# A change to a kernel

A Trainium2 kernel in raw Bass. Each change is traced through the code before it is run; then its result is given, and at the end why.

## The inputs

From the reference program:

~~~python
D_MODEL = 1024
BATCH = 1
SEQ = 256
DEPTH = 2
N_META = 16
ATT_BLOCK = 128
ATT_HEADS = 16
ATT_HEAD_DIM = 64
DN_HEADS = 8
DN_HEAD_DIM = 128
DN_CONV = 4
DN_CHUNK = 64
FFN_DIM = 2816
FFN_CONV = 3
N_ATTN_LAYERS = (DEPTH + 1) // 2
N_DN_LAYERS = DEPTH // 2
ATT_HD = ATT_HEADS * ATT_HEAD_DIM
DN_HD = DN_HEADS * DN_HEAD_DIM
ATT_IN = 4 * ATT_HD + ATT_HEADS
DN_IN = 4 * DN_HD + 2 * DN_HEADS
EPS = 1e-6
NEG = -1e30
N_A = DEPTH // 2
N_B = DEPTH - N_A
H_A = 16
NOPE_A = 64
ROPE_A = 32
V_A = 64
Q_LORA = 768
KV_LORA = 256
WIDTH_A = H_A * V_A
QBLOCK = 128
H_B = 16
HD_B = 64
WIDTH_B = H_B * HD_B
MOBA_BLOCK = 256
MOBA_TOPK = 3
QCHUNK = 8
THETA = 10000.0
LN_EPS = 1e-5
RMS_EPS = 1e-6
ALPHA = (2 * DEPTH) ** 0.25
BETA = (8 * DEPTH) ** (-0.25)
_drawn_inputs = setup_inputs
def setup_inputs(seed=0):
    out = dict(first_inputs(seed))
    for name, value in second_inputs(seed + 1).items():
        if name != "x":
            out[name + "_2"] = value
    return out
def setup_inputs(seed=0):
    import zlib
    import numpy as np
    out = dict(_drawn_inputs(seed))
    spreads = {}
    factors = {'mla_q_norm_2': 8.0, 'mla_kv_norm_2': 8.0}
    for name, (base, spread) in spreads.items():
        noise = np.random.default_rng([zlib.crc32(name.encode()), seed]).standard_normal(out[name].shape)
        drawn = base * np.exp(spread * noise) if base else spread * noise
        out[name] = __import__('jax').numpy.asarray(drawn.astype(out[name].dtype))
    for name, factor in factors.items():
        out[name] = (out[name] * factor).astype(out[name].dtype)
    return out
~~~

## The kernel

This version passes the check below. Parts that the changes do not touch are left out, as marked.

~~~python
from contextlib import ExitStack
import numpy as np
import concourse.bass as bass
from concourse import mybir
F32 = mybir.dt.float32
F32R = mybir.dt.float32r
ALU = mybir.AluOpType
ACT = mybir.ActivationFunctionType
AX = mybir.AxisListType.X
P = 128
D = 1024
KT = D // P
# ... lines 13 to 19 left out
DNH = 8
C = 96
NC = 3
TP = C * NC
PAD = TP - T
SLOTS = 3
LEVELS = 5
# ... lines 27 to 38 left out
def tables():
# ... lines 40 to 76 left out
    lev = [((j // (2 * b) == i // (2 * b)) & (i % (2 * b) < b) & (j % (2 * b) >= b)) * 1.0
           for b in (BASE << n for n in range(LEVELS - 1))]
# ... lines 79 to 134 left out
        before = self.base + self.n
# ... lines 136 to 143 left out
def build(nc, x, table, params, w, out):
# ... lines 145 to 151 left out
    with ctx:
# ... lines 153 to 257 left out
        d_in = put("d_in", [DNH, TP], C)
# ... lines 259 to 296 left out
        dn = {n: sem("dn_" + n) for n in (
            "tap", "conv", "sq", "ssq", "root", "inv", "gate", "bq", "bk", "row", "diff", "kn", "qn", "vt", "vt_out",
            "kk", "qq", "kt", "kt_out", "dec", "erow", "at", "qk", "qd", "raw", "negexp", "fixed", "two", "rows", "bg", "bgt",
            "pair", "clear", "x", "x_out", "dd", "d", "t", "d_in", "ks", "r", "u", "u_out", "o", "o_out", "s_up", "s_new",
# ... lines 301 to 1205 left out
        def ffn_dve(dve, st, f):
            o0 = 0 if f == 0 else META
            def step(u, r):
# ... lines 1209 to 1211 left out
                for back in (1, 2):
                    lo = max(o0, back)
                    for half, y in ((0, g_y), (1, u_y)):
                        ins = nc.vector.scalar_tensor_tensor(y[:, r, lo:T], bank[2 * r + half][:, lo - back:T - back],
                                                             conv_w(f, j, half, 2 - back), y[:, r, lo:T], ALU.mult, ALU.add)
                        if back == 1:
# ... lines 1218 to 1220 left out
                    if back == 1:
# ... lines 1222 to 1254 left out
        def dn_pe(pe):
# ... lines 1256 to 1287 left out
                        spread_decay(0)
                    if d == DNH - 2 and which == 3:
                        pe.wait_ge(dn["bgt_out"], 1)
                    feature(d, which)
                    if d and which < 2:
                        head_sum(d - 1, which)
                    if d == DNH - 2 and which == 0:
                        turn_gates()
            def spread_norm(h):
                if h == 0:
                    pe.wait_ge(dn["inv"], 1)
                    pe.wait_ge(dn["rows"], 3)
                wait(pe, dn["qn"], h)
                wait(pe, dn["kn"], h)
                nc.tensor.matmul(bank[1][:, 0:T], sel_r[:, DNH + h, :], inv_r[:, 0, :], start=True, stop=True).then_inc(dn["bk"], 1)
                nc.tensor.matmul(bank[0][:, 0:T], sel_r[:, h, :], inv_r[:, 0, :], start=True, stop=True).then_inc(dn["bq"], 1)
            def spread_decay(h):
                if h == 0:
                    pe.wait_ge(dn["rows"], 3)
                    pe.wait_ge(dn["fixed"], 2)
                wait(pe, dn["dec"], h)
                gc_of = sum_gc_r[:, 0:C]
                nc.tensor.matmul(bank[5][0:C, 0:TP], gc_of, rows_d[:, h, :], start=True, stop=False)
                for c in range(NC):
                    cc = slice(c * C, (c + 1) * C)
                    nc.tensor.matmul(bank[5][0:C, cc], rows_d[:, h, cc], gc_neg_r[:], start=False, stop=False)
                nc.tensor.matmul(bank[5][0:C, 0:TP], ident_r[:], later_r[:], start=False, stop=True).then_inc(dn["diff"], 1)
                wait(pe, dn["erow"], h)
                nc.tensor.matmul(bank[4][:, 0:TP], sum_gc_r, rows_d[:, h, :], start=True, stop=True).then_inc(dn["row"], 1)
            def turn_values(h):
                wait(pe, dn["vt_out"], h - 1)
                if h == DNH - 1:
                    pe.wait_ge(dn["v_last"], 1)
                for c in range(NC):
                    mm = nc.tensor.transpose(bank[6 + h % 2][0:C, c * P:(c + 1) * P], v_all[:, h, c * C:(c + 1) * C], ident)
                mm.then_inc(dn["vt"], 1)
            def prepare(h):
                pe.wait_ge(dn["kn"], h + 1)
                pe.wait_ge(dn["qn"], h + 1)
                if h == 0:
                    pe.wait_ge(dn["conv"], 3 * DNH)
                    pe.wait_ge(dn["root"], 1)
                wait(pe, dn["at"], h)
                wait(pe, dn["qk"], h)
                for c in range(NC):
                    cc = slice(c * C, (c + 1) * C)
                    mm = nc.tensor.matmul(kq_psum[:, c, 0:2 * C], kn_all[:, h, cc], kq_all[:, h, :, cc], start=True, stop=True)
                mm.then_inc(dn["kk"], 1)
                wait(pe, dn["kt_out"], NC * h)
                for c in range(NC):
                    mm = nc.tensor.transpose(bank[2][0:C, c * P:(c + 1) * P], kn_all[:, h, c * C:(c + 1) * C], ident)
                mm.then_inc(dn["kt"], 1)
            def compact(h):
                pe.wait_ge(dn["pair"], h + 1)
                if h == 0:
                    pe.wait_ge(dn["gate"], DNH)
                for c in range(NC):
                    n = (h * NC + c) * BASE
                    mm = nc.tensor.matmul(bank[3][0:C, n:n + BASE], x_st[:, h % 4, c * C:(c + 1) * C], tb("own_place"),
                                          start=True, stop=True)
                mm.then_inc(dn["block"], 1)
            small_pe(pe, "w_beta_a", bank[3][:, 0:T], 64)
            for d in range(DNH):
                project(d)
            spread_norm(0)
            for h in range(DNH):
                if h + 1 < DNH:
                    spread_norm(h + 1)
                    spread_decay(h + 1)
                prepare(h)
                if h:
                    compact(h - 1)
            pe.wait_ge(dn["kt_out"], NC * DNH)
            pe.wait_ge(dn["at"], DNH)
            pe.wait_ge(dn["qk"], DNH)
            compact(DNH - 1)
            pe.wait_ge(dn["low"], 1)
            pe.wait_ge(dn["from"], 16)
            for k in range(BASE - 1, 0, -1):
                nc.tensor.matmul(bank[ROW_BANK[k - 1]][0:C, 0:DNH * NC * k], row_from[:, (k - 1) * C:k * C],
# ... lines 1368 to 1374 stand in the diff
                    mm = nc.tensor.matmul(left(bank[n % 2][0:C, cc], n // DNH), a_tr[:, n % DNH, cc],
                                          left(d_in[:, n % DNH, cc], n // DNH), start=True, stop=True)
# ... lines 1377 to 1383 stand in the diff
                                          right(d_tr[:, n % DNH, cc], n // DNH), start=True, stop=True)
                mm.then_inc(dn["dd"], 1)
            def turn(n):
                pe.wait_ge(dn["d"], n + 1)
                wait(pe, dn["d_in"], n - 1)
                for c in range(NC):
                    cc = slice(c * C, (c + 1) * C)
# ... lines 1391 to 1404 stand in the diff
                pe.wait_ge(dn["osq"], hd + 1)
                if hd == 0:
                    pe.wait_ge(dn["s_new"], 2 * DNH)
                n_t = width(TAIL)
                for g in range(GROUPS):
                    at = TAIL[0] + g * n_t
                    mm = nc.tensor.matmul(bank[6][ROW * g:ROW * (g + 1), 0:n_t], tb("two_of")[:, ROW - hd:2 * ROW - hd],
                                          sq[:, hd % 2, at:at + n_t], start=hd == 0, stop=hd == DNH - 1)
                mm.then_inc(dn["osum"], 1)
            for c in range(NC):
                cc = slice(c * C, (c + 1) * C)
                def first_half(hd):
                    g = c * DNH + hd
                    if c:
                        pe.wait_ge(dn["s_new"], g - DNH + 1)
                        wait(pe, dn["r"], g - 1 - DNH)
                        nc.tensor.matmul(bank[hd % 2][0:C, 0:P], kn_all[:, hd, cc], s_t[:, hd, :], start=True,
                                         stop=True).then_inc(dn["ks"], 1)
                def second_half(hd):
                    g = c * DNH + hd
                    if c:
                        pe.wait_ge(dn["r"], g + 1 - DNH)
                        rhs = r_st[:, hd % 2, :]
                    else:
                        rhs = vb_all[:, hd, 0, :]
                        if hd == 0:
                            pe.wait_ge(dn["d"], LEVELS * DNH)
                            pe.wait_ge(dn["vt_out"], DNH)
                    wait(pe, dn["u_out"], g - 1)
                    nc.tensor.matmul(bank[2 + hd % 2][0:C, 0:P], d_tr[:, hd, cc], rhs, start=True, stop=True).then_inc(dn["u"], 1)
                def third(hd):
                    g = c * DNH + hd
                    pe.wait_ge(dn["u_out"], g + 1)
                    wait(pe, dn["o_out"], g - 1)
                    if c:
                        nc.tensor.matmul(bank[4 + hd % 2][:, 0:C], s_t[:, hd, :], qd_all[:, hd, cc], start=True, stop=False)
                    nc.tensor.matmul(bank[4 + hd % 2][:, 0:C], u_st[:, hd % 2, :], qk_all[:, hd, cc], start=c == 0,
                                     stop=True).then_inc(dn["o"], 1)
                    if c < NC - 1:
                        wait(pe, dn["s_new"], g - 1)
                        nc.tensor.matmul(bank[6 + hd % 2][:, 0:P], kd_all[:, hd, c, :], u_st[:, hd % 2, :], start=True,
                                         stop=True).then_inc(dn["s_up"], 1)
                for hd in range(DNH + (2 if c < NC - 1 else 4)):
                    if hd < DNH:
                        first_half(hd)
                    if 0 <= hd - 1 < DNH:
                        second_half(hd - 1)
                    if 0 <= hd - 2 < DNH:
                        third(hd - 2)
                    if c == NC - 1 and hd >= 4:
                        squares(hd - 4)
            def spread_o(hd):
                n_t, (b0, at) = width(TAIL), O_SPREAD[hd]
                for g in range(GROUPS):
                    r = slice(ROW * g, ROW * (g + 1))
                    mm = nc.tensor.matmul(bank[b0 + g][:, at:at + n_t], tb("row_to")[r, hd * P:(hd + 1) * P], rstd[r, 0:n_t],
                                          start=True, stop=True)
                mm.then_inc(dn["ospread"], 1)
            keep_clock(8)
            pe.wait_ge(dn["oinv"], 1)
            for hd in range(DNH):
                spread_o(hd)
            for k in range(KT - 2):
                pe.wait_ge(dn["olo"], k + 1)
                for j in range(4):
                    out_part(pe, "w_dn_out", "post2", o_op, TAIL, None, False, j, [k])
            pe.wait_ge(dn["olo"], KT)
            for j in range(4):
                out_part(pe, "w_dn_out", "post2", o_op, TAIL, None, False, j, [KT - 2, KT - 1])
            def add(j):
                out_add(pe, "w_dn_out", "post2", TAIL, False, j)
            add(0)
            out_part(pe, "w_dn_out", "post2", o_op, TAIL, None, False, 4, range(KT))
            add(1)
            add(2)
            out_part(pe, "w_dn_out", "post2", o_op, TAIL, None, False, 5, range(KT))
            add(3)
            add(4)
            out_part(pe, "w_dn_out", "post2", o_op, TAIL, None, False, 6, range(KT))
            add(5)
# ... lines 1485 to 1490 left out
        def dn_act(act, st):
# ... lines 1492 to 1603 left out
            for n in range((LEVELS - 1) * DNH):
                act.wait_ge(dn["t"], n + 1)
                src, dst = by_chunk(bank[4 + n % 2][0:C, 0:TP]), by_chunk((d_in if n >= DNH else d_tr)[:, n % DNH, :])
                if n >= DNH:
                    src, dst = lower(src, n // DNH), lower(dst, n // DNH)
                nc.scalar.activation(dst, src, ACT.Copy).then_inc(dn["d_in"], 1)
# ... lines 1610 to 1640 left out
        def dn_dve(dve, st):
# ... lines 1642 to 1646 left out
            def conv(d, which, y):
                dve.wait_ge(dn["tap"], 3 * d + which + 1)
                for back in (1, 2, 3):
                    ins = nc.vector.scalar_tensor_tensor(y[:, d, PAD + back:TP], dn_bank(d, which)[:, 0:T - back],
                                                         dn_conv_w(d, which, 3 - back), y[:, d, PAD + back:TP], ALU.mult, ALU.add)
                    if back < 3:
# ... lines 1653 to 1674 left out
                st.settle()
                st(nc.vector.tensor_scalar(g_pad[bb, PAD:TP], sd_c[bb], neg_a[bb], None, ALU.mult))
                st.settle()
                for c in range(NC):
                    cc = slice(c * C, (c + 1) * C)
                    ins = nc.vector.tensor_tensor_scan(bg[bb, cc], one_row[bb, 0:C], g_pad[bb, cc], 0.0, ALU.mult, ALU.add)
                    st(ins) if c < NC - 1 else ins.then_inc(dn["bg"], 1)
            def two_parts():
                dve.wait_ge(dn["bg"], 2)
                st.settle()
                st(nc.vector.tensor_copy(rows_d[0:64, 0, :], bg[0:64]))
                st.settle()
                st(nc.vector.tensor_copy(bg_two[0:64], rows_d[0:64, 0, :].bitcast(F32)))
                st(nc.vector.tensor_tensor(bg_two[64:128], bg[0:64], rows_d[0:64, 0, :].bitcast(F32), ALU.subtract))
            def own_rows():
                st.settle()
                nc.vector.tensor_tensor(rows_d[:], bg_two[:].unsqueeze(1).to_broadcast([P, DNH, TP]),
                                        tb("own_head").unsqueeze(2).to_broadcast([P, DNH, TP]), ALU.mult).then_inc(dn["rows"], 1)
            def selectors(half):
                rows = slice(DNH * half, DNH * (half + 1))
                nc.vector.tensor_tensor(sel_r[:, rows, :], ones.unsqueeze(1).to_broadcast([P, DNH, P]),
                                        tb("own_half")[:, rows].unsqueeze(2).to_broadcast([P, DNH, P]), ALU.mult).then_inc(dn["rows"], 1)
            def inverses():
                n_t = width(FULL)
                high, both = inv_r[:, 1, 0:n_t], inv_r[:, 1, n_t:2 * n_t]
                dve.wait_ge(dn["root"], 1)
                st(nc.vector.reciprocal(rstd[:, 0:n_t], root[:, 0:n_t]))
                st.settle()
                st(nc.vector.tensor_copy(high, rstd[:, 0:n_t]))
                st.settle()
                st(nc.vector.scalar_tensor_tensor(both, high.bitcast(F32), tb("minus_low"), rstd[:, 0:n_t], ALU.mult, ALU.add))
                st.settle()
                nc.vector.tensor_tensor(grouped(inv_r[:, 0, :]), both.bitcast(F32).unsqueeze(1).to_broadcast([P, GROUPS, n_t]),
                                        tb("own_group").unsqueeze(2).to_broadcast([P, GROUPS, n_t]), ALU.mult).then_inc(dn["inv"], 1)
            def gate_factors():
                dve.wait_ge(dn["eg"], 1)
                st(nc.vector.tensor_scalar(nbz[:], eg_t[:], -1.0, None, ALU.mult))
            def normalise(h):
                dve.wait_ge(dn["bk"], h + 1)
                nc.vector.tensor_tensor(kn_all[:, h, PAD:TP], kn_all[:, h, PAD:TP], bank[1][:, 0:T], ALU.mult).then_inc(dn["kn"], 1)
                dve.wait_ge(dn["bq"], h + 1)
                nc.vector.scalar_tensor_tensor(qd_all[:, h, PAD:TP], qd_all[:, h, PAD:TP], P ** -0.5, bank[0][:, 0:T],
                                               ALU.mult, ALU.mult).then_inc(dn["qn"], 1)
            def prep(h):
                dve.wait_ge(dn["kk"], h + 1)
                dve.wait_ge(dn["dec"], h + 1)
                dve.wait_ge(dn["bgt_out"], 1)
                for c in range(NC):
                    cc = slice(c * C, (c + 1) * C)
                    ins = nc.vector.scalar_tensor_tensor(a_tr[:, h, cc], kq_psum[:, c, 0:C], bg_t[:, c, h:h + 1], dec[:, h % 2, cc],
                                                         ALU.mult, ALU.mult)
                    st(ins) if c < NC - 1 else ins.then_inc(dn["at"], 1)
                dve.wait_ge(dn["erow"], h + 1)
                dve.wait_ge(dn["qn"], h + 1)
                nc.vector.tensor_tensor(qd_all[:, h, :], qd_all[:, h, :], e_row[:, h % 2, :], ALU.mult).then_inc(dn["qd"], 1)
                nc.vector.tensor_tensor(by_chunk(qk_all[:, h, :]), kq_psum[:, :, C:2 * C], by_chunk(dec[:, h % 2, :]), ALU.mult).then_inc(dn["qk"], 1)
            for d in range(DNH):
                project(d)
                if d == 3:
                    gates()
                if d == 4:
                    two_parts()
                if d == 5:
                    own_rows()
                if d in (1, 2):
                    selectors(d - 1)
            normalise(0)
            for h in range(DNH):
                if h + 1 < DNH:
                    normalise(h + 1)
                prep(h)
            st.settle()
            dve.wait_ge(dn["kt_out"], NC * DNH)
            gate_factors()
            dve.wait_ge(dn["unit"], 1)
            inv3, part3 = by_block(inv_b), by_block(part_b)
            for k in range(BASE - 1, 0, -1):
                dve.wait_ge(dn["rows8"], BASE - k)
                row = bank[ROW_BANK[k - 1]][0:C, 0:DNH * NC * k].rearrange("p (n t) -> p n t", t=k)
                st(nc.vector.tensor_tensor(part3[:, :, 0:k], inv3[:, :, k:k + 1].to_broadcast([C, DNH * NC, k]), row, ALU.mult))
# ... lines 1755 to 1765 stand in the diff
                    dve.wait_ge(dn["clear"], lv)
                    wait(dve, dn["dd"], n - DNH - 1)
                    dve.wait_ge(dn["x"], n - DNH + 1)
# ... lines 1769 to 1774 stand in the diff
                    k, lv = n - 2, (n - 2) // DNH
                    dve.wait_ge(dn["dd"], k - DNH + 1)
                    nc.vector.tensor_tensor(upper(by_chunk(d_tr[:, k % DNH, :]), lv), upper(by_chunk(d_tr[:, k % DNH, :]), lv),
                                            upper(by_chunk(bank[2 + k % 2][0:C, 0:TP]), lv), ALU.subtract).then_inc(dn["d"], 1)
            for c in range(NC):
                def residual(hd):
                    g = (c - 1) * DNH + hd
                    dve.wait_ge(dn["ks"], g + 1)
                    dve.wait_ge(dn["u"], c * DNH + hd - 1)
                    dve.wait_ge(dn["vt_out"], DNH)
                    nc.vector.scalar_tensor_tensor(r_st[:, hd % 2, :], bank[hd % 2][0:C, 0:P], nbz[:, c, hd:hd + 1],
                                                   vb_all[:, hd, c, :], ALU.mult, ALU.add).then_inc(dn["r"], 1)
                def state(hd):
                    g = c * DNH + hd
                    dve.wait_ge(dn["s_up"], g + 1)
                    if c == 0:
                        nc.vector.tensor_copy(s_t[:, hd, :], bank[6 + hd % 2][:, 0:P]).then_inc(dn["s_new"], 1)
                    else:
                        nc.vector.scalar_tensor_tensor(s_t[:, hd, :], s_t[:, hd, :], g_last[:, hd, c:c + 1],
                                                       bank[6 + hd % 2][:, 0:P], ALU.mult, ALU.add).then_inc(dn["s_new"], 1)
                def gated(hd):
                    dve.wait_ge(dn["o_out"], 2 * DNH + hd + 1)
                    dve.wait_ge(dn["gates"], 1)
                    nc.vector.tensor_tensor(o_gate[:, hd, TAIL[0]:T], o_raw[:, hd, PAD + TAIL[0]:TP], o_gate[:, hd, TAIL[0]:T],
                                            ALU.mult).then_inc(dn["ot"], 1)
                for hd in range(DNH + (2 if c < NC - 1 else 4)):
                    if hd < DNH and c:
                        residual(hd)
                    if 2 <= hd < DNH + 2 and c < NC - 1:
                        state(hd - 2)
                    if c == NC - 1 and hd >= 4:
                        gated(hd - 4)
            dve.wait_ge(dn["oroot"], 1)
            n_t = width(TAIL)
            nc.vector.reciprocal(rstd[:, 0:n_t], root[:, 0:n_t]).then_inc(dn["oinv"], 1)
            dve.wait_ge(dn["ot"], DNH)
            for hd in range(DNH + 1):
                if hd < DNH:
                    dve.wait_ge(dn["ospread"], DNH if hd else 1)
                    b0, at = O_SPREAD[hd]
                    o_cols = grouped(o_gate[:, hd, TAIL[0]:T])
                    nc.vector.scalar_tensor_tensor(o_cols, o_cols, pr("o_gain"), banks[:, b0:b0 + 4, at:at + n_t],
                                                   ALU.mult, ALU.mult).then_inc(dn["onorm"], 1)
                if hd:
                    dve.wait_ge(dn["ohi"], hd)
                    nc.vector.tensor_tensor(o_lo[:, hd - 1, TAIL[0]:T], o_gate[:, hd - 1, TAIL[0]:T],
                                            o_hi[:, hd - 1, TAIL[0]:T].bitcast(F32), ALU.subtract).then_inc(dn["olo"], 1)
            out_dve(dve, "w_dn_out")
        def left(ap, lv):
            b = BASE << (lv - 1)
            return ap[:, 0:b] if C % (2 * b) else ap.rearrange("p (n a b) -> p n a b", a=2, b=b)[:, :, 0, :]
        def right(ap, lv):
            b = BASE << (lv - 1)
            return ap[:, b:min(2 * b, C)] if C % (2 * b) else ap.rearrange("p (n a b) -> p n a b", a=2, b=b)[:, :, 1, :]
        def by_block(ap):
# ... lines 1830 to 1835 stand in the diff
            b = BASE << (lv - 1)
            if C % (2 * b):
                return ap[:, :, 0:b] if which == 0 else ap[:, :, b:min(2 * b, C)]
            return ap.rearrange("p c (n a b) -> p c n a b", a=2, b=b)[:, :, :, which, :]
        def lower(ap, lv):
            return half_of(ap, lv, 0)
        def upper(ap, lv):
            return half_of(ap, lv, 1)
        def dn_pool(pool):
            pool.wait_ge(chunk_used, chunk("w_dn", DNH - 1, 3) + 1)
            nc.gpsimd.tensor_copy(by_block(inv_b), tb("own_place").unsqueeze(1).to_broadcast([C, DNH * NC, BASE])).then_inc(dn["unit"], 1)
            for n in range(DNH):
                pool.wait_ge(dn["at"], n + 1)
                if n >= 4:
                    pool.wait_ge(dn["block"], n - 3)
                split = "p (c b t) -> p c b t"
                blocks_of = tb("own_block").unsqueeze(1).unsqueeze(3).to_broadcast([C, NC, C // BASE, BASE])
                nc.gpsimd.tensor_tensor(x_st[:, n % 4, :].rearrange(split, c=NC, t=BASE), a_tr[:, n, :].rearrange(split, c=NC, t=BASE),
                                        blocks_of, ALU.mult).then_inc(dn["pair"], 1)
            for lv in range(1, LEVELS):
                pool.wait_ge(dn["block"], DNH)
                if lv >= 3:
                    pool.wait_ge(dn["dd"], (lv - 2) * DNH)
                half = lv % 2 * 2
                nc.gpsimd.memset(x_st[:, half:half + 2, :], 0.0).then_inc(dn["clear"], 1)
        def latent_pe(pe):
            c0, c1 = META, T
            two_products(pe, "w_latent", (bank[0][:, c0:c1], bank[1][:, c0:c1]), (c0, c1), X_BASE["post3"])
            lat_sum(pe, 0)
            for j in range(2, KT):
                pe.wait_ge(sq_ready, sq0["lat_q"] + j - 1)
                weights_here(pe, "w_latent", j // 4, j % 4)
                for k in range(KT):
                    if j == KT - 1 and k == KT // 2:
                        spread_pe(pe, "lat_q")
                    mm = product(bank[j % 2][:, c0:c1], j % 4, k * P, x_op, k, (c0, c1), k == 0, k == KT - 1)
                mm.then_inc(chunk_used, 1)
                lat_sum(pe, j - 1)
            lat_sum(pe, KT - 1)
            small_pe(pe, "w_k_rope", bank[3][:, c0:c1], P)
            pe.wait_ge(lat_t, QL)
            spread_pe(pe, "lat_kv")
            pe.wait_ge(kr_seen, 1)
            nc.tensor.matmul(bank[3][:, c0:c1], tb("rot32"), kr_raw[:], start=True, stop=True).then_inc(kr_rot, 1)
        def lat_sum(pe, j):
            if j < QL:
                sum_tile(pe, "lat_q", j, QL, (META, T), where=7)
            else:
                sum_tile(pe, "lat_kv", j - QL, KVL, (META, T), where=2)
        z_lat = sem("z_lat")
        def latent_act(act, st):
            c0, c1 = META, T
            x_split_act(act, h, (c0, c1), X_BASE["post3"], (h_ready, 3 * KT))
            split = out_splits(act, split_hi, "w_latent")
            def tile(j):
                act.wait_ge(chunk_used, out_tile_done("w_latent", j))
                nc.scalar.activation(m[:, j, c0:c1], bank[j % 2][:, c0:c1], ACT.Copy).then_inc(z_lat, 1)
                name, jj = ("lat_q", j) if j < QL else ("lat_kv", j - QL)
                square(act, bank[j % 2][:, c0:c1], name, jj, (c0, c1))
                split(j)
            def high(j):
                act.wait_ge(lat_t, j + 1)
                nc.scalar.activation(lat_op[0][:, j, c0:c1], m[:, j, c0:c1], ACT.Copy).then_inc(lat_hi_ready, 1)
            for j in range(QL + 1):
                if j == QL - 1:
                    prime(act, "lat_q")
                tile(j)
            rms_root(act, "lat_q", QL * P, (c0, c1), root)
            tile(KT - 1)
            for j in range(QL):
                high(j)
            rms_root(act, "lat_kv", KVL * P, (c0, c1), root2, where=2)
            act.wait_ge(chunk_used, chunk("w_k_rope", 0, 3) + 1)
            nc.scalar.activation(kr_raw[:], bank[3][:, c0:c1], ACT.Copy).then_inc(kr_seen, 1)
            small_splits(act, split_hi, "w_k_rope")
            for j in range(QL, KT):
                high(j)
        def latent_dve(dve, st):
            c0, c1 = META, T
            split = out_splits(dve, split_lo, "w_latent")
# ... lines 1916 to 2171 left out
~~~

## The check

Each version is built for the chip and then run in the instruction-level simulator with its race detector on. The run must end, and the outputs must be finite and agree with the reference within bounds. A version can fail by a data race, a semaphore race, a deadlock, NaN or inf, wrong values, a read of memory that it has not written, or a refusal by the build. The simulator fills memory that was never written with NaN and refuses most reads of bytes that still belong to an earlier tile. The race detector takes semaphore waits and drains, with what follows from them, as order. Queue order serves between TensorE's matmuls and transposes, except in the row-tile case below; on another engine it does not order a compute instruction's write after an earlier compute instruction's read, whatever the distance. It also counts as data races, when nothing orders them, two engines on one PSUM bank and 32-partition quadrant, reads included; two matmuls from different row tiles of one tiling mode into one bank and quadrant; and two Pool instructions in which different Q7 cores both read or both write the same 16 partitions, the cores being counted from each operand's start partition. A wait on an engine's compute instruction covers its earlier compute instructions. Most reads of SBUF or PSUM bytes last written under another tensor's name are refused, padding included.

## Change 1, to the kernel above

~~~diff
--- before.py
+++ after.py
@@ -1368,7 +1368,10 @@
                                  by_block(low)[:, :, 0:k], start=True, stop=True).then_inc(dn["rows8"], 1)
             keep_clock(30, 3)
             def x_of(n):
-                pe.wait_ge(dn["d_in"], n - DNH + 1)
+                if n < 2 * DNH:
+                    pe.wait_ge(dn["d"], n - DNH + 1)
+                else:
+                    pe.wait_ge(dn["d_in"], n - DNH + 1)
                 wait(pe, dn["x_out"], n - DNH - 1)
                 for c in range(NC):
                     cc = slice(c * C, (c + 1) * C)
@@ -1377,7 +1380,9 @@
                 mm.then_inc(dn["x"], 1)
             def update(n):
                 pe.wait_ge(dn["x_out"], n - DNH + 1)
-                pe.wait_ge(dn["d"], n - 1)
+                pe.wait_ge(dn["d_in"], min(n - DNH + 1, DNH))
+                if n >= DNH + 2:
+                    pe.wait_ge(dn["d"], n - 1)
                 for c in range(NC):
                     cc = slice(c * C, (c + 1) * C)
                     mm = nc.tensor.matmul(right(bank[2 + n % 2][0:C, cc], n // DNH), x_slot(n)[:, cc],
@@ -1391,14 +1396,16 @@
                     src = d_in if n < DNH else d_tr
                     mm = nc.tensor.transpose(bank[4 + n % 2][0:C, cc], src[:, n % DNH, cc], ident[0:C, 0:C])
                 mm.then_inc(dn["t"], 1)
-            for n in range(LEVELS * DNH + 4):
-                if DNH <= n < LEVELS * DNH:
+            for n in range(DNH, LEVELS * DNH + 4):
+                if n < DNH + DNH // 2:
+                    turn(2 * (n - DNH))
+                    turn(2 * (n - DNH) + 1)
+                if n < LEVELS * DNH:
                     x_of(n)
                 if DNH <= n - 2 < LEVELS * DNH:
                     update(n - 2)
-                back = n - (0 if n < DNH else 3)
-                if n < DNH or DNH <= back < (LEVELS - 1) * DNH:
-                    turn(back)
+                if DNH <= n - 3 < (LEVELS - 1) * DNH:
+                    turn(n - 3)
                 if turn_at(n) is not None:
                     turn_values(turn_at(n))
             def squares(hd):
@@ -1755,11 +1762,13 @@
                 st.settle()
                 st(nc.vector.tensor_tensor(inv3[:, :, 0:k], inv3[:, :, 0:k], part3[:, :, 0:k], ALU.subtract))
                 st.settle()
-            for n in range(DNH):
+            def expand(n):
                 full = d_in[:, n, :].rearrange("p (c b t) -> p c b t", c=NC, t=BASE)
                 own = inv3[:, n * NC:(n + 1) * NC, :].unsqueeze(2).to_broadcast([C, NC, C // BASE, BASE])
                 blocks_of = tb("own_block").unsqueeze(1).unsqueeze(3).to_broadcast([C, NC, C // BASE, BASE])
                 nc.vector.tensor_tensor(full, own, blocks_of, ALU.mult).then_inc(dn["d"], 1)
+            for n in range(EXPAND_AT[0]):
+                expand(n)
             for n in range(DNH, LEVELS * DNH + 2):
                 if n < LEVELS * DNH:
                     lv = n // DNH
@@ -1769,6 +1778,8 @@
                     masks = tb("levels")[:, (lv - 1) * C:lv * C].unsqueeze(1).to_broadcast([C, NC, C])
                     nc.vector.tensor_tensor(lower(by_chunk(x_slot(n)), lv), lower(by_chunk(bank[n % 2][0:C, 0:TP]), lv),
                                             lower(masks, lv), ALU.mult).then_inc(dn["x_out"], 1)
+                for k in range(expanded(n), expanded(n + 1)):
+                    expand(k)
                 if n - DNH in SPLIT_AT:
                     split_lo(dve, "w_dn_out", 0, 2 + SPLIT_AT.index(n - DNH))
                 if n > DNH + 1:
@@ -1830,6 +1841,9 @@
             return ap.rearrange("p (n t) -> p n t", t=BASE)
         def by_chunk(ap):
             return ap.rearrange("p (c t) -> p c t", c=NC)
+        EXPAND_AT = (3, 4, 6, 8)
+        def expanded(n):
+            return EXPAND_AT[min(n - DNH, len(EXPAND_AT) - 1)]
         def x_slot(n):
             return x_st[:, n // DNH % 2 * 2 + n % 2, :]
         def half_of(ap, lv, which):
~~~

### Trace

1. The diff, hunk by hunk.
   - Hunk 1, `x_of(n)`: for n = 8..15 the wait becomes `dn["d"] >= n-7`; for n >= 16 it stays `dn["d_in"] >= n-7`. It touches d_in, a_tr and banks 0/1.
   - Hunk 2, `update(n)`: adds `dn["d_in"] >= min(n-7, 8)`; the `d >= n-1` wait is kept only for n >= 10. It touches x_st, d_tr and banks 2/3.
   - Hunk 3, PE loop: starts at n = 8; first-level turns go two per trip for n = 8..11. Banks 4/5, semaphore t.
   - Hunk 4, DVE: the eight-trip expansion becomes `expand(n)`, with only three calls before the level loop.
   - Hunk 5, DVE: the remaining expansions follow `x_out` in the level loop.
   - Hunk 6: `EXPAND_AT = (3, 4, 6, 8)` and `expanded(n)`.

2. Is every head expanded once, in order? `range(EXPAND_AT[0])` gives heads 0, 1, 2. At n=8, `range(3, 4)` gives 3; at n=9, `range(4, 6)` gives 4, 5; at n=10, `range(6, 8)` gives 6, 7; at n=11 the min clamps both ends to 8, giving nothing. The first subtraction comes under `n > DNH + 1`, so at n=10, with k=8, after heads 6 and 7. Count d therefore still means: 1..8 expansions, 9 onward subtractions. No renumbering arises. The inner loop variable k is reassigned by `k, lv = n - 2, ...` before its use there, and `EXPAND_AT` stands beside `by_chunk`, which the same functions already use.

3. PE order in the first trips. n=8: turn(0), turn(1), x_of(8). n=9: turn(2), turn(3), x_of(9). n=10: turn(4), turn(5), x_of(10), update(8). n=11: turn(6), turn(7), x_of(11), update(9), turn(8). n=12: x_of(12), update(10), turn(9). The t sequence is 0..7, 8, 9, ..., which is what ACT's `act.wait_ge(dn["t"], n + 1)` assumes. The last trip with a turn is n=34, turn(31), so 32 turns meet ACT's 32 trips.

4. Can PE and DVE block each other? DVE posts d=3, then waits x>=1. PE needs d>=1 and d>=2 for turns 0 and 1, d>=1 for x_of(8); x becomes 1. DVE posts x_out=1 and d=4, then waits x>=2. PE needs d>=3, d>=4 and d_in>=1, 2 for turns 2 and 3; ACT gives d_in from t alone. x=2. DVE posts x_out=2, d=6, then at n=10 waits dd>=1 and x>=3. PE needs d>=5, d>=6 for turns 4 and 5, posts x=3 after x_out>=1, and update(8) needs x_out>=1, d_in>=1: dd=1. DVE posts x_out=3, d=7, 8, then subtraction k=8 gives d=9. PE at n=11 needs d>=7, d>=8, x_out>=2, then update(9) with d_in>=2 gives dd=2, and turn(8) with d>=9, d_in>=7. DVE n=11 needs dd>=2, x>=4, both already reachable. The Pool clear for level 1 waits only for `block >= 8`, posted before this loop. The start-up runs through with no cycle.

5. A middle trip and the end. n=16: x_of(16) needs d_in>=9, from turn(8) issued at n=11; update(14) needs d_in>=7, d>=13, that is subtraction 12, which DVE issues on its trip 14; turn(13) needs d>=14, on DVE trip 15. DVE trip 16 waits x>=9, which precedes those on PE. At n=41, update(39) needs d>=38, subtraction 37, on DVE trip 39, before DVE's last trip 41. This spacing holds.

6. Does x_of(8) read d_in before it is written? It reads `left(d_in[:, 0, cc], 1)` and d>=1 means expand(0) is done. x_of(15) waits d>=8. For later levels ACT rewrites the lower part of d_in; x_of(16) waits d_in>=9, the copy of turn(8). Does ACT overwrite d_in[:, 0] while x_of(8) or turn(0) still reads? That copy waits t>=9, and turn(8) follows both on PE; a wait covers earlier PE instructions. Ordered.

7. x_of no longer waits for d_in in level 1, so who now covers d_tr in update? update(8) waits d_in>=1 and update(15) waits d_in>=8, exactly the copies of heads 0 and 7. From update(16) d_tr also holds subtraction 8, count d=9, and `d >= 15` covers it. DVE's subtraction reads ACT-written d_tr: dd>=1 follows update(8), which waited d_in>=1, so order passes through PE.

8. update(8) and update(9) lose d>=7 and d>=8. Bank 2 could still be in use by DVE's `row` reads from `ROW_BANK`. update(8) waits x_out>=1, and that DVE instruction follows all the row reads; the wait covers them. Between updates, update(10) reuses bank 2 after d>=9, subtraction 8, and update(11) bank 3 after d>=10. No same-bank overlap.

9. Banks 0/1: x_of(8) writes bank 0 after d>=1, which covers earlier DVE reads; x_of(10) waits x_out>=1, the read of bank 0 by x_out(8). An older ACT reader of banks 0/1 was formerly covered by d_in. Here the shown last readers before this phase are DVE's `normalise` and row reads; ACT's earlier lines are left out. Banks 4/5: turn(2) waits d_in>=1, turn(8) waits d_in>=7, the copy of turn(6) out of bank 4.

10. x_st: x_out(8) writes slot 2 after clear>=1; x_out(10) reuses it after dd>=1; the level-3 clear waits dd>=8. None of these counts shift. Expansions 3..7 write distinct d_in heads, so PE reads of other heads do not overlap. Their inputs inv_b were settled by `st.settle()` before, and no printed line overwrites inv_b before trip 10.

11. `turn_values(turn_at(n))` now runs only for n >= 8. If `turn_at` named any n below 8 those transposes would vanish. Its definition is left out; nothing printed indicates a value there, and the loop's end at 44, past the last update at n=41, suits late positions.

12. New operands: none; matmul shapes and partitions are unchanged, so no new row tile meets a bank. The Trainium skill's TensorE page has MATMULs start and complete in program order, which supports the counts on t, x and dd.

13. The riskiest new access is update(8) reading ACT-written d_tr now that x_of waits on d; `pe.wait_ge(dn["d_in"], min(n - DNH + 1, DNH))` closes it. The remaining doubt is the unprinted `turn_at` and older ACT reads. The forecast is a pass.

Verdict before the run: it passes the check (chance of passing: 88 in 100).

### Result

The version passed the check.

## Why change 1 passed

A near version deadlocked:

~~~text
DeadlockException: Deadlock detected!
simulate(): machine quiescent with 23 timeline(s) still parked — deadlock:
  Core 0: PE waits for DVE, DVE waits for PE.
  The program has branches, so an instruction said to be still to come may never run.
  Core 0: PE is stuck at I-3497 (Matmult, kernel.py:1387): dn_d (Sem205) is 6 and must be >= 7. DVE I-10571 (TensorTensor, kernel.py:1768) would add 1, but comes
~~~

From that version to this one:

~~~diff
--- before.py
+++ after.py
@@ -1382,5 +1382,6 @@
                 pe.wait_ge(dn["x_out"], n - DNH + 1)
                 pe.wait_ge(dn["d_in"], min(n - DNH + 1, DNH))
-                pe.wait_ge(dn["d"], n - 1)
+                if n >= DNH + 2:
+                    pe.wait_ge(dn["d"], n - 1)
                 for c in range(NC):
                     cc = slice(c * C, (c + 1) * C)
~~~

The change could most easily have broken at the start of the level loop, in the cycle between PE's `update(8)` and DVE's trip 10. DVE enters the loop with three expansions posted; trips 8 and 9 bring `d` to 4 and then 6. On trip 10 DVE first runs `wait(dve, dn["dd"], n - DNH - 1)`, that is dd >= 1, and only after posting `x_out` expands heads 6 and 7. That dd comes from `update(8)`.

The near version kept `pe.wait_ge(dn["d"], n - 1)` without a guard, so `update(8)` asked for d >= 7. The message says the same: `dn_d` "is 6 and must be >= 7", and DVE's TensorTensor would add the 1. Each engine waits for the other.

`if n >= DNH + 2:` removes that wait for `update(8)` and `update(9)`. Their `d_tr` data is covered by `pe.wait_ge(dn["d_in"], min(n - DNH + 1, DNH))`, and the banks' earlier DVE reads by the wait on `x_out`. From `update(10)` on, d >= 9 means subtraction 8, which follows all eight expansions, so the bank reuse stays ordered.

The deciding rule, that a wait must not need an increment standing behind a wait on its own result, follows from the code; the message confirms it.

On a chip. No chip run of this version is shown, and a pass in the simulator leaves that open.

The trace in hindsight. The forecast was right. Step 4 decided it: it ran trips 8 to 11 with counts and had `update(8)` need only x_out>=1 and d_in>=1 before dd=1, which frees DVE to expand heads 6 and 7. Step 8 noted the dropped d>=7 and d>=8 but tested only bank reuse, not the cycle that d>=7 would have made; d>=8 makes none, since `turn(7)` already waits for it earlier on the same trip. Step 9 on older ACT readers of banks 0/1 and step 11 on `turn_at` rested on left-out lines; the pass settles both for this run.

To carry over. When producers are moved later into a loop that itself waits on a consumer, recount every consumer wait on the shared semaphore: a count that was free before the move can ask for an increment standing behind the consumer's own result.
